# A change to a kernel

A Trainium2 kernel in raw Bass. Each change is traced through the code before it is run; then its result is given, and at the end why.

## The inputs

From the reference program:

~~~python
D_MODEL = 1024
BATCH = 1
SEQ = 512
DEPTH = 2
DEC_BATCH = 1
DEC_SEQ = 2048
PAST_LEN = 128
H_A = 6
HEAD_A = 64
A_W = H_A * HEAD_A
LORA_W = 64
LORA_A = 64
DECAY_SCALE = math.exp(-0.5)
H_B = 6
D_NOPE = 64
D_ROPE = 32
D_QK = D_NOPE + D_ROPE
D_V = 64
B_W = H_B * D_V
Q_RANK = 192
KV_RANK = 128
ROPE_THETA = 10000.0
Q_BLOCK = 128
C_GROUPS = 4
C_W = 256
C_GW = C_W // C_GROUPS
CHUNK = 128
D_MIX = A_W + B_W + C_W
CONV_W = 3
A_CONV_COLS = 3 * A_W + 2 * LORA_W + 2 * LORA_A
IN_COLS = A_CONV_COLS + A_W + Q_RANK + KV_RANK + D_ROPE + B_W + 3 * C_W
NORM_EPS = 1e-6
GN_EPS = 64e-5
kernel_name = "hybrid_rwkv7_mla_gmlp_encoder"
_drawn_inputs = setup_inputs
def setup_inputs(seed: int = 0) -> dict:
    key = jax.random.key(seed)
    ks = jax.random.split(key, 32)
    n = lambda i, shape: jax.random.normal(ks[i], shape, jnp.float32)
    D = D_MODEL
    conv_base = jnp.array([0.25, 1.0, 0.25], jnp.float32)[None, :, None]
    return {
        'x_prompt': n(0, (BATCH, SEQ, D)),
        'x_sample': n(1, (DEC_BATCH, DEC_SEQ, D)),
        'c_prompt': n(2, (BATCH, D)),
        'c_sample': n(3, (DEC_BATCH, D)),
        'norm_w': 1.0 + 0.02 * n(4, (DEPTH, D)),
        'ada_w': n(5, (DEPTH, D, 3 * D)) * (0.5 * D ** -0.5),
        'ada_b': 0.1 * n(6, (DEPTH, 3 * D)),
        'w_in': n(7, (DEPTH, D, IN_COLS)) * D ** -0.5,
        'conv_a': conv_base + 0.1 * n(8, (DEPTH, CONV_W, A_CONV_COLS)),
        'decay_w0': 0.5 * n(9, (DEPTH, 2, A_W)),
        'decay_up': n(10, (DEPTH, 2, LORA_W, A_W)) * (0.5 * LORA_W ** -0.5),
        'iclr_a0': 0.5 * n(11, (DEPTH, 2, A_W)),
        'iclr_up': n(12, (DEPTH, 2, LORA_A, A_W)) * (0.5 * LORA_A ** -0.5),
        'k_k': 0.85 + 0.05 * n(13, (DEPTH, A_W)),
        'k_a': 1.0 + 0.05 * n(14, (DEPTH, A_W)),
        'r_k': 0.1 * n(15, (DEPTH, H_A, HEAD_A)),
        'gn_w': 1.0 + 0.02 * n(16, (DEPTH, A_W)),
        'gn_b': 0.02 * n(17, (DEPTH, A_W)),
        'q_norm_w': 1.0 + 0.02 * n(18, (DEPTH, Q_RANK)),
        'w_uq': n(19, (DEPTH, Q_RANK, H_B * D_QK)) * Q_RANK ** -0.5,
        'kv_norm_w': 1.0 + 0.02 * n(20, (DEPTH, KV_RANK)),
        'w_ukv': n(21, (DEPTH, KV_RANK, H_B * (D_NOPE + D_V))) * KV_RANK ** -0.5,
        'qk_q_norm_w': 1.0 + 0.02 * n(22, (DEPTH, D_QK)),
        'qk_k_norm_w': 1.0 + 0.02 * n(23, (DEPTH, D_QK)),
        'sgu_ln_w': 1.0 + 0.02 * n(24, (DEPTH, C_W)),
        'sgu_ln_b': 0.02 * n(25, (DEPTH, C_W)),
        'w_s': n(26, (DEPTH, C_GROUPS, CHUNK, CHUNK)) * (0.5 * CHUNK ** -0.5),
        'b_s': 1.0 + 0.1 * n(27, (DEPTH, C_GROUPS, CHUNK)),
        'w_out': n(28, (DEPTH, D_MIX, D)) * D_MIX ** -0.5,
    }
def setup_inputs(seed=0):
    import zlib
    import numpy as np
    out = dict(_drawn_inputs(seed))
    spreads = {}
    factors = {'norm_w': 3.784,
     'decay_up': 3.206,
     'k_k': 200.0,
     'k_a': 3.819,
     'gn_w': 187.608,
     'gn_b': 190.743,
     'q_norm_w': 26.461,
     'w_uq': 3.477,
     'kv_norm_w': 29.683,
     'qk_q_norm_w': 29.965,
     'qk_k_norm_w': 27.729,
     'sgu_ln_w': 52.528,
     'sgu_ln_b': 48.112,
     'b_s': 12.842}
    for name, (base, spread) in spreads.items():
        noise = np.random.default_rng([zlib.crc32(name.encode()), seed]).standard_normal(out[name].shape)
        drawn = base * np.exp(spread * noise) if base else spread * noise
        out[name] = __import__('jax').numpy.asarray(drawn.astype(out[name].dtype))
    for name, factor in factors.items():
        out[name] = (out[name] * factor).astype(out[name].dtype)
    return out
~~~

## The kernel

This version passes the check below. Parts that the changes do not touch are left out, as marked.

~~~python
import itertools
import math
from contextlib import ExitStack, contextmanager
import numpy as np
import concourse.bass as bass
from concourse import mybir
F32 = mybir.dt.float32
ALU = mybir.AluOpType
ACT = mybir.ActivationFunctionType
AX = mybir.AxisListType
P = 128
D = 1024
KD = D // P
T0, T1 = 512, 2048
T = T0 + T1
G = 512
NG = T // G
TPG = G // P
NT = T // P
LAYERS = 2
HA, DH = 6, 64
BA = HA * DH // P
CH = 64
NCONV = 11
# ... lines 25 to 27 left out
HB, DQK, DN, DR, DV = 6, 96, 64, 32, 64
QR, KVR = 192, 128
CW, CG, CGW = 256, 4, 64
Z_CQ, Z_CKV, Z_KR, Z_GB, Z_U, Z_V, Z_GC, WT = 0, 192, 320, 352, 736, 992, 1248, 1504
SUB = 32
SCW = BA * 4 * CH
# ... lines 34 to 41 stand in the diff
    def __init__(self, banks=8, base=0):
        self.order, self.at, self.n, self.banks, self.base = [], {}, {"act": 0, "dve": 0}, banks, base
    def add(self, label, engine):
        self.n[engine] += 1
        self.at[label] = len(self.order)
        self.order.append((engine, self.n[engine]))
    def bank(self, label):
        return self.base + self.at[label] % self.banks
# ... lines 50 to 58 left out
def stage(nc, names):
    with ExitStack() as ctx:
        sems = [ctx.enter_context(nc.semaphore(f"{n}_{next(STAGES)}")) for n in names.split()]
        with nc.Block() as block:
            yield (block, *sems)
        for s in sems:
            nc.sync.sem_clear(s)
        nc.all_engine_barrier()
class Chain:
    def __init__(self, eng, sem):
        self.eng, self.sem, self.n = eng, sem, 0
    def link(self, ins):
        self.n += 1
        ins.then_inc(self.sem, 1)
        return self.n
    def wait(self, n=None):
        self.eng.wait_ge(self.sem, self.n if n is None else n)
def build(nc, d):
    ctx = ExitStack()
    with ctx:
# ... lines 79 to 85 stand in the diff
        eps = sb("eps", [P, 4])
        ident = kc[:, K_ID:K_ID + P]
        sems = [dict(nc=nc, d=d, ps=ps, kc=kc, col=cols[l], amod=amod, eps=eps, ident=ident) for l in range(LAYERS)]
        wt_in = ctx.enter_context(nc.semaphore("wt_in"))
        wtb_in = ctx.enter_context(nc.semaphore("wtb_in"))
# ... lines 91 to 130 left out
def modulation_products(pe, ps, ada, sg, k):
    for b in range(2):
        for c in range(2):
            at = 512 * (2 * b + c)
            last = pe.matmul(ps[64 * c:64 * c + 2, BANK_M + b, :], sg[:, k, :], ada[:, at:at + 512], start=(k == 0), stop=(k == KD - 1))
    return last
def modulation_turned(pe, ps, rows, ident):
    for b in range(2):
        for m in range(4):
            for c in range(2):
                half, at = slice(64 * c, 64 * c + 2), 2 * (4 * b + m)
                last = pe.transpose(ps[:, BANK_M + c, at:at + 2], rows[half, 512 * b + m * P:512 * b + (m + 1) * P], ident[half, 64 * c:64 * c + 2])
    return last
def modulation_columns(v, ps, col, amod, summed):
    made = ps[:, BANK_M:BANK_M + 2, 0:16].rearrange("p c (b m s) -> p b s c m", b=2, s=2)
    column = lambda at: col[:, at:at + KD].rearrange("p (c m) -> p c m", c=2).unsqueeze(1).to_broadcast([P, 2, 2, 4])
    scale, shift = (amod[:, :, n, :].rearrange("p s (c m) -> p s c m", c=2) for n in range(2))
# ... lines 148 to 151 left out
def feature_projection(l, wf_a, wf_b, wt_a, wt_in, wtb_in, hT0, h0_in, go, g_sent, st, src0, xc0, cols, sg, nc, d, ps, kc, col, amod, eps, ident):
    NS, NO, NA = 4, 4, 6
    NPAIR, HN, HK = NFB // 2, G // 2, KD // 2
# ... lines 155 to 166 left out
    with ExitStack() as ctx:
        def sb(name, shape):
            return ctx.enter_context(nc.sbuf_tensor(f"feat{l}_" + name, shape, F32))
# ... lines 170 to 185 left out
        with stage(nc, "x_in zeroed square_sums roots normed turned_in modulated copied c11 combined products sums t_made edges centre tapped conv kept0 kept1 o0 o1 o2 o3 first0 first1 first2 first3 "
# ... lines 187 to 278 left out
            def _(p):
                def root(g):
# ... lines 281 to 285 left out
                    p.tensor_tensor(ss[:, 2, :], ss[:, 1, :], eps[:, 0:1].to_broadcast([P, TPG]), ALU.pow).then_inc(roots, 1)
                def weight_sums(n):
# ... lines 288 to 296 left out
                    p.tensor_tensor(S[:, 0, :, :], block_(1, 0), block_(1, 1), ALU.add).then_inc(sums, 1)
                    p.wait_ge(sums, 4 * n + 1)
                    p.tensor_tensor(S[:, 1, :, :], S[:, 0, :, :], block_(0, 0), ALU.subtract).then_inc(sums, 1)
                    p.tensor_tensor(S[:, 2, :, :], block_(0, 0), block_(1, 0), ALU.subtract).then_inc(sums, 1)
                    p.wait_ge(sums, 4 * n + 2)
                    p.tensor_tensor(S[:, 3, :, :], block_(0, 1), S[:, 1, :, :], ALU.subtract).then_inc(sums, 1)
                def edge(g, m):
                    n = NCONV * g + m
                    output_whole(p, g, m)
                    if g == 0 and m == 0:
                        p.wait_ge(zeroed, 1)
# ... lines 308 to 312 left out
                    p.tensor_copy(carry[:, (g + 1) % 2, m, :], z[n % NS][:, G:G + 2]).then_inc(edges, 1)
# ... lines 314 to 328 left out
            def _(a):
                def square(g, j):
# ... lines 331 to 333 left out
                    else:
                        a.wait_ge(first[j], 16)
                    if g or j:
                        a.wait_ge(square_sums, TPG * g + j)
                    a.activation(squares, x[:, j, :], ACT.Square, accum_out=ss[:, 0, j:j + 1]).then_inc(square_sums, 1)
                def middle(g, m):
                    n = NCONV * g + m
                    a.wait_ge(edges, n + 1)
                    if n >= NO:
                        a.wait_ge(o_sent[n % NO], 16 * (n // NO))
                    a.activation(co[n % NO][:, 0:width(g)], z[n % NS][:, 1:1 + width(g)], ACT.Copy,
                                 scale=col[:, C_CONV + NCONV + m:C_CONV + NCONV + m + 1]).then_inc(centre, 1)
                if l == 0:
# ... lines 347 to 353 stand in the diff
                if l == 0:
                    a.wait_ge(c_in, 16 * (1 + LAYERS))
                    a.activation(sg[:, :, :], ct[:, :, :], ACT.Silu).then_inc(silu, 1)
                for j in range(TPG):
                    square(0, j)
                if l == 0:
                    a.wait_ge(made, 1)
                    for b in range(2):
                        a.activation(mrows[64:66, 512 * b:512 * (b + 1)], ps[64:66, BANK_M + b, :], ACT.Copy).then_inc(rows_s, 1)
                for n in range(NG * NPAIR + 1):
                    g, i = divmod(n, NPAIR)
                    if n < NG * NPAIR:
# ... lines 366 to 368 left out
                        a.activation(u[n % 2][:, :], ps[:, BANK_A, 0:HN], ACT.Copy).then_inc(copied, 1)
# ... lines 370 to 374 left out
                    if n < NG * NPAIR:
                        a.wait_ge(products, made_by_pe(n, p2))
                        output_free(a, g, 2 * i)
                        a.activation(output(g, 2 * i)[:, 0:HN], ps[:, BANK_A, 0:HN], ACT.Copy).then_inc(c11, 1)
# ... lines 379 to 382 left out
            def _(v):
                def normalise(g):
                    v.wait_ge(roots, 2 * g + 2)
                    for j in range(TPG):
                        v.tensor_scalar(x[:, j, :], x[:, j, :], ss[:, 2, j:j + 1], None, ALU.mult).then_inc(normed, 1)
# ... lines 388 to 406 left out
                def side_taps(g, m):
                    n = NCONV * g + m
                    out, src, w = co[n % NO], z[n % NS], width(g)
                    before, after = (col[:, C_CONV + t * NCONV + m:C_CONV + t * NCONV + m + 1] for t in (0, 2))
                    v.wait_ge(centre, n + 1)
                    if g == T0 // G:
                        v.scalar_tensor_tensor(out[:, 0:1], src[:, 0:1], before, out[:, 0:1], ALU.mult, ALU.add)
                        v.scalar_tensor_tensor(out[:, 2:w], src[:, 2:w], before, out[:, 2:w], ALU.mult, ALU.add).then_inc(tapped, 1)
# ... lines 415 to 483 left out
                def turn(g, k):
                    b = h_bank(g, k)
                    if g:
                        pe.wait_ge(modulated, KD * g + k - 3)
                        if k == 3 and g in (2, 3):
                            pe.wait_ge(gate_s, g - 1)
                    if k == 0:
                        pe.wait_ge(normed, TPG * (g + 1))
                    for j in range(TPG):
                        last = pe.transpose(ps[:, b, j * P:(j + 1) * P], x[:, j, k * P:(k + 1) * P], ident)
                    last.then_inc(turned_in, 1)
# ... lines 495 to 562 left out
    HALF = (slice(0, CH), slice(CH, P))
# ... lines 564 to 567 left out
    PT = len(pieces) // NT
# ... lines 569 to 595 left out
        def sb(name, shape):
            return ctx.enter_context(nc.sbuf_tensor(f"prep{l}_" + name, shape, F32))
# ... lines 598 to 780 left out
                def turn(g):
                    a.wait_ge(solved, g + 1)
                    a.activation(M[:, :, :].rearrange("p c (h i) -> p c h i", h=2), Z[:, :, :].rearrange("p i (h c) -> p c h i", h=2), ACT.Copy).then_inc(turned, 1)
# ... lines 784 to 1059 left out
def rwkv_scan(l, piece_sent, zb, rope, z0_in, step0, rows0_in, blocks0_in, nc, d, ps, kc, col, amod, eps, ident):
    NH2 = 2 * HB
    HALF = (slice(0, CH), slice(CH, P))
# ... lines 1063 to 1079 left out
        T = [[("T", nxt, m)] if more else [] for m in range(BA)]
        A = [[("A", nxt, m)] if more else [] for m in range(BA)]
        turn = [[("QK", q - 1, n)] if q else [] for n in range(2)]
# ... lines 1083 to 1095 left out
    at, emptied_by, bank_of, bank_before = {}, {}, {}, {}
# ... lines 1097 to 1108 left out
        at[u] = number[u]
# ... lines 1110 to 1117 left out
    with ExitStack() as ctx:
        def sb(name, shape):
            return ctx.enter_context(nc.sbuf_tensor(f"scan{l}_" + name, shape, F32))
# ... lines 1121 to 1125 left out
        X = [sb(f"X{n}", [P, 2, HA, SUB]) for n in range(2)]
# ... lines 1127 to 1132 left out
        S = [sb(f"S{n}", [P, 2, BA, CH]) for n in range(4)]
# ... lines 1134 to 1143 left out
        va = sb("va", [P, HB, DV + 1])
# ... lines 1145 to 1150 left out
        with stage(nc, "zeroed loaded rows_in0 rows_in1 rows_in2 blocks_in0 blocks_in1 z_in0 z_in1 filled act_out dve_out spread ends_in pend_m "
# ... lines 1152 to 1471 left out
            def _(pe):
                pe.wait_ge(zeroed, 3)
                for u in order:
# ... lines 1475 to 1510 left out
                    elif name == "XT":
                        wait_for(pe, "Y", q)
                        for h in range(HA):
                            for s in range(2):
                                for p in range(2):
                                    into, rows, cols_ = off_block(s, p)
# ... lines 1517 to 1531 left out
                    elif name == "W1":
                        for e in range(2):
                            for m in range(BA):
                                for o in range(2):
                                    for p in range(2):
                                        c0 = CH * (BA * e + m)
                                        last = pe.matmul(ps[HALF[o], b0 + p, c0:c0 + CH], t[HALF[p], e, m, p, HALF[o]], XT[q % 2][HALF[p], p ^ e, BA * o + m, :], start=True, stop=True)
                    elif name == "U":
# ... lines 1540 to 1544 left out
                        for m in range(BA):
                            for e in range(2):
                                at_ = 1 if s ^ e == 0 else 7
                                c0 = CH * (BA * e + m)
# ... lines 1549 to 1582 left out
                    elif name == "QK":
                        (n,) = rest
                        pe.wait_ge(rotated, q + 1)
                        for h in range(HB):
                            last = pe.transpose(ps[0:DQK, b0 + h // 3, (h % 3) * P:(h % 3 + 1) * P], qks[q % 2][:, HB * n + h, :], ident)
                    last.then_inc(filled, 1)
def mla_attention(l, late, late_in, qk, odd_out, tile0, tile0_in, last_head_sent, nc, d, ps, kc, col, amod, eps, ident):
# ... lines 1590 to 1624 stand in the diff
            return g - GROUPS if h else None
        n = (GROUPS - 1) * h + k - 1 - 2
        return None if n < 0 else GROUPS * (n // (GROUPS - 1)) + n % (GROUPS - 1) + 1
    with ExitStack() as ctx:
# ... lines 1629 to 1686 stand in the diff
                        sp.dma_start(oa0[:, e, :], d["oa"][e * T:e * T + P, :]).then_inc(tile0_in, 16)
                    sp.dma_start(z0, d["zt"][0:P, Z_GB:WT]).then_inc(tile0_in, 16)
                    sp.dma_start(x0, (d["x"] if l == 0 else d["xs"])[0:P, :]).then_inc(tile0_in, 16)
                    sp.dma_start(gn, d["gn"][:, 0:G].rearrange("(m p) t -> p m t", p=P)).then_inc(tile0_in, 16)
# ... lines 1691 to 1718 stand in the diff
                        last_head_sent if h == HB - 1 else sent[h % 2], 16)
                sp.wait_ge(late_in, 48 * (l + 1))
                sp.wait_ge(sent0, 16 * ((HB + 1) // 2))
# ... lines 1722 to 1898 stand in the diff
    BW = HB * DV
    wo, ws, ln = late
    residual_of, result_to = d["x"] if l == 0 else d["xs"], d["out"] if l == LAYERS - 1 else d["xs"]
    order = []
    for n in range(NT):
# ... lines 1904 to 1906 left out
        if n + 1 < NT:
# ... lines 1908 to 1912 left out
    with ExitStack() as ctx:
        def sb(name, shape):
            return ctx.enter_context(nc.sbuf_tensor(f"fin{l}_" + name, shape, F32))
# ... lines 1916 to 1930 left out
        with stage(nc, "in0 in1 in2 in3 rest0 rest1 rest2 rest3 gates silu yb_s filled act_out dve_out stats rsv lnd yc_s cent squared vars rsn ya_s added chain sent0 sent1 sent2 sent3 "
# ... lines 1932 to 1935 left out
            arrived, rest, sent = (in0, in1, in2, in3), (rest0, rest1, rest2, rest3), (sent0, sent1, sent2, sent3)
# ... lines 1937 to 1941 left out
            def wait_own(eng, n):
                if n == 0:
                    eng.wait_ge(tile0_in, 16 * 8 * (l + 1))
                else:
                    eng.wait_ge(arrived[n % TPG], 48 * (n // TPG + (n % TPG > 0)))
# ... lines 1947 to 1949 left out
            def _(sp):
                def load_own(n):
                    b = n % TPG
                    rows = slice(n * P, (n + 1) * P)
                    sp.dma_start(oa[b][:, 0, :], d["oa"][rows, :]).then_inc(arrived[b], 16)
                    sp.dma_start(oa[b][:, 1, :], d["oa"][T + n * P:T + (n + 1) * P, :]).then_inc(arrived[b], 16)
                    sp.dma_start(z[b][:, :], d["zt"][rows, Z_GB:WT]).then_inc(arrived[b], 16)
                    sp.dma_start(x[b][:, :], residual_of[rows, :]).then_inc(rest[b], 16)
# ... lines 1958 to 1986 left out
                def turned_out(u):
                    name, n = u
                    b0, nb = (3, 3) if name == "yb" else (6, 2)
                    a.wait_ge(filled, uses.ready(u))
                    a.activation(yT[n % TPG][:, b0:b0 + nb, :].rearrange("p b t -> p (b t)"), ps[:, uses.bank(u), 0:nb * P], ACT.Copy).then_inc(act_out, 1)
# ... lines 1992 to 2013 left out
            def _(v):
# ... lines 2015 to 2084 left out
                for n in range(NT):
# ... lines 2086 to 2101 left out
                    if more and n == FIRST + KD:
                        v.wait_ge(turned, 1)
                        modulation_columns(v, ps, cols[l + 1], amod, amod_s)
            @block.tensor
            def _(pe):
# ... lines 2107 to 2116 left out
                for u in order:
# ... lines 2118 to 2126 left out
                    elif name == "p":
# ... lines 2128 to 2138 left out
                        if more and c[0] == 0 and n == FIRST + KD:
                            last.then_inc(filled, 1)
                            pe.wait_ge(rows_s, 4)
                            modulation_turned(pe, ps, mrows, ident).then_inc(turned, 1)
                            continue
                    else:
                        turn, first, nb, ready = {"yb": (ob[j], 0, 3, yb_s), "ya": (oa[j][:, 0, :], 0, 3, ya_s), "yc": (z[j], V_, 2, yc_s)}[name]
                        pe.wait_ge(ready, n + 1)
                        for m in range(nb):
                            last = pe.transpose(b[:, m * P:(m + 1) * P], turn[:, first + m * P:first + (m + 1) * P], ident)
                    last.then_inc(filled, 1)
def shape_constants():
    a, b = np.arange(P)[:, None], np.arange(P)[None, :]
    chunk = a // CH == b // CH
# ... lines 2153 to 2158 stand in the diff
        forward = (half ^ s) == 0
        strict, incl, over = (np.where(forward, x, y) for x, y in ((j < i, j > i), (j <= i, j >= i), (j >= i, j <= i)))
        strict_v, incl_v = (np.where(forward, y, x) for x, y in ((j < i, j > i), (j <= i, j >= i)))
        for q, m in enumerate((np.where(half == 0, incl, incl_v), strict, strict_v, np.where(half == 0, incl_v, incl))):
            k[:, K_MA + 256 * s + q * CH:K_MA + 256 * s + (q + 1) * CH] = m
        k[:, K_KX + CH * s:K_KX + CH * (s + 1)] = over & same
        k[:, K_KX + CH * (2 + s):K_KX + CH * (3 + s)] = incl & same
    c, r = np.arange(SUB)[None, :], j % SUB
    k[:, K_BX:K_BX + SUB] = np.where(j < SUB, r >= c, r <= c)
# ... lines 2168 to 2178 left out
def kernel(**i):
# ... lines 2180 to 2182 left out
    L = LAYERS
# ... lines 2184 to 2188 left out
    consts, rope = shape_constants()
# ... lines 2190 to 2194 left out
    rows = np.concatenate([a["ada_b"], a["qk_q_norm_w"], a["qk_k_norm_w"],
# ... lines 2196 to 2222 left out
~~~

## The check

Each version is built for the chip and then run in the instruction-level simulator with its race detector on. The run must end, and the outputs must be finite and agree with the reference within bounds. A version can fail by a data race, a semaphore race, a deadlock, NaN or inf, wrong values, a read of memory that it has not written, or a refusal by the build. The simulator fills memory that was never written with NaN and refuses most reads of bytes that still belong to an earlier tile. The race detector takes semaphore waits and drains, with what follows from them, as order. Queue order serves between TensorE's matmuls and transposes, except in the row-tile case below; on another engine it does not order a compute instruction's write after an earlier compute instruction's read, whatever the distance. It also counts as data races, when nothing orders them, two engines on one PSUM bank and 32-partition quadrant, reads included; two matmuls from different row tiles of one tiling mode into one bank and quadrant; and two Pool instructions in which different Q7 cores both read or both write the same 16 partitions, the cores being counted from each operand's start partition. A wait on an engine's compute instruction covers its earlier compute instructions. Most reads of SBUF or PSUM bytes last written under another tensor's name are refused, padding included.

## Change 1, to the kernel above

~~~diff
--- before.py
+++ after.py
@@ -34,8 +34,8 @@
 C_NORM, C_CONV, C_W0, C_A0, C_KK, C_KA, C_RK, C_GNW, C_GNB, C_QN, C_KVN, C_BS, C_QKW, C_ADAB, C_ALL = np.cumsum(
     [0, 8, 33, 6, 6, 3, 3, 3, 3, 3, 2, 1, 4, 2, 16]).tolist()
 R_ADAB, R_QKW, R_LNW, R_LNB, R_ALL = np.cumsum([0, 3 * D, 2 * DQK, CW, CW]).tolist()
-K_ID, K_BD, K_MA, K_KX, K_BX, K_RST, K_HS, K_HT, K_ALL = np.cumsum(
-    [0, 128, 128, 512, 4 * CH, SUB, 512, BA * (32 * (BA - 1) + HA), P]).tolist()
+K_ID, K_BD, K_MA, K_KX, K_BX, K_RST, K_HS, K_HT, K_Q, K_I2, K_ALL = np.cumsum(
+    [0, 128, 128, 512, 4 * CH, SUB, 512, BA * (32 * (BA - 1) + HA), P, SUB, DV]).tolist()
 def slot_of(kind, parity):
     return ((3, 2, 0, 1), (0, 1, 3, 2))[parity % 2][kind]
 class Uses:
@@ -79,7 +79,7 @@
         def sb(name, shape, c=ctx):
             return c.enter_context(nc.sbuf_tensor(name, shape, F32))
         ps = ctx.enter_context(nc.psum_tensor("ps", [P, 8, 512], F32))
-        kc = sb("kc", [P, K_ALL])
+        kc = sb("kc", [P, K_Q])
         cols = [sb(f"col{l}", [P, C_ALL]) for l in range(LAYERS)]
         sg = sb("sg", [P, KD, 2])
         amod = sb("amod", [P, 2, 2, KD])
@@ -347,7 +347,7 @@
                     a.dma_start(ct[:, :, :], d["c"]).then_inc(c_in, 16)
                     for n in range(LAYERS):
                         a.dma_start(cols[n][:, :], d["cols"][n * P:(n + 1) * P, :]).then_inc(c_in, 16)
-                    a.dma_start(kc[:, :], d["consts"]).then_inc(consts_in, 16)
+                    a.dma_start(kc[:, :], d["consts"][:, 0:K_Q]).then_inc(consts_in, 16)
                 for c in range(2):
                     n0 = R_ADAB + 2 * D + 512 * c
                     a.dma_start(gb[64 * c:64 * c + 2, :], d["rows"][l:l + 1, n0:n0 + 512].to_broadcast([2, 512])).then_inc(bias_in, 16)
@@ -1590,35 +1590,33 @@
     SCALE = DQK ** -0.5
     NSLOT = 1 + T1 // P
     GROUPS = 1 + T1 // G
-    KB1 = T1 // P
+    KB0, KB1 = T0 // P, T1 // P
+    NPART = P // SUB
     slots = [(h, s) for h in range(HB) for s in range(NSLOT)]
     NS = len(slots)
-    BANK_T, BANK_O, BANK_F = 4, 6, 7
-    HALF = (slice(0, DN), slice(DN, P))
-    STRIP = [slice(DR * n, DR * (n + 1)) for n in range(4)]
-    KEYS = (0, 2, 1, 3)
+    NCH = 2 * NS
+    BANK_O, BANK_F = 6, 7
+    F_SUM, F_TURN = TPG * DV, TPG * DV + 8
     LAST_IN_WO = HB - 2 + HB % 2
-    def group_of(n):
-        h, s = slots[n]
+    def group_of(m):
+        h, s = slots[m // 2]
         return GROUPS * h + (1 + (s - 1) // TPG if s else 0)
-    last_slot = {group_of(n): n for n in range(NS)}
-    exp_count = []
-    for h, s in slots:
-        done = exp_count[-1][-1] if exp_count else 0
-        exp_count.append([done + 1 + c if s == 0 else done + 1 + c // 2 for c in range(4)])
-    pairs = [(g, i) for g in range(GROUPS * HB) for i in range(2 if g % GROUPS == 0 else KB1 // 2)]
+    def units_of(m):
+        return 2 * TPG if slots[m // 2][1] == 0 else 2
+    last_chunk = {group_of(m): m for m in range(NCH)}
+    pairs = [(g, i) for g in range(GROUPS * HB) for i in range(KB0 // 2 if g % GROUPS == 0 else KB1 // 2)]
     due, at = [], 0
     while at < len(pairs):
-        n, now = len(due), []
-        while at < len(pairs) and len(now) < 2 and last_slot[pairs[at][0]] <= n - 2:
+        m, now = len(due), []
+        if last_chunk[pairs[at][0]] <= m - 3:
             now.append(pairs[at])
             at += 1
         due.append(now)
     def final_pair(u):
         g, i = u
-        return i == (1 if g % GROUPS == 0 else KB1 // 2 - 1)
-    def summed_in(n):
-        return [g for g, i in due[n] if final_pair((g, i))] if 0 <= n < len(due) else []
+        return i == (KB0 // 2 - 1 if g % GROUPS == 0 else KB1 // 2 - 1)
+    def summed_in(m):
+        return [g for g, i in due[m] if final_pair((g, i))] if 0 <= m < len(due) else []
     def buffer_user_before(g):
         h, k = divmod(g, GROUPS)
         if k == 0:
@@ -1629,58 +1627,39 @@
         def sb(name, shape):
             return ctx.enter_context(nc.sbuf_tensor(f"att{l}_" + name, shape, F32))
         heads_in = (late[0][:, :, :].rearrange("p k n -> p (k n)"), qk[:, :])
-        first = sb("first", [DQK, 2, T0])
-        Q_N, Q_R, K_N, K_R = 0, T, 2 * T, 2 * T + T0 + 2 * G
-        Vs = [sb(f"V{b}", [P, NT, DV + 1]) for b in range(2)]
+        Q0, K0 = 0, T
+        Vs = [sb(f"V{b}", [P, NT, DV]) for b in range(2)]
         outs = [sb("out0", [P, NT, DV]), odd_out]
-        pr = sb("pr", [P, 2, 4 * G])
-        PTp = sb("PTp", [P, TPG, G])
+        pr = sb("pr", [P, 4, 2 * G])
+        PTp = sb("PTp", [P, KB0, G])
         PTs = [sb(f"PT{b}", [P, KB1, G]) for b in range(2)]
         oT = sb("oT", [P, 2, G])
-        halves = sb("halves", [P, TPG, DV])
-        mx = sb("mx", [P, 2, 4])
-        nb = sb("nb", [P, 2, 4])
-        sums = sb("sums", [P, 2, GROUPS, TPG, 2])
-        rec = sb("rec", [P, 2, TPG])
+        mx = sb("mx", [P, 2, 2 * TPG])
+        mr = sb("mr", [P, 2, SUB])
+        nb = sb("nb", [P, 2, 2 * TPG])
+        sums = sb("sums", [P, 2, GROUPS, TPG, NPART])
+        rec = sb("rec", [P, TPG])
+        fold = sb("fold", [P, K_ALL - K_Q])
         def turned_to(g):
             h, k = divmod(g, GROUPS)
             return PTs[((GROUPS - 1) * h + k - 1) % 2] if k else PTp
-        def evict_target(n, x):
-            h, s = slots[n]
-            if s == 0:
-                return PTp[:, 0:TPG, x * P:(x + 1) * P]
-            j = (s - 1) % TPG
-            return turned_to(group_of(n))[:, TPG * x:TPG * (x + 1), j * P:(j + 1) * P]
-        bank = lambda b: ps[:, b, :].rearrange("p (j c) -> p j c", c=P)
-        with stage(nc, "in0 in1 first_in second_in v_in0 v_in1 scored maxed exps turned act_t dve_t summed o_out o_turned normed sent0 sent1 zeroed chain") as (
-                block, in0, in1, first_in, second_in, v_in0, v_in1, scored, maxed, exps, turned, act_t, dve_t, summed, o_out, o_turned, normed, sent0, sent1, zeroed, chain):
+        def banks_of(m):
+            return 2 * (m % 3)
+        with stage(nc, "in0 in1 first_in second_in v_in0 v_in1 scored maxed max_turned crossed spread negated exps flipped summed o_out o_turned normed sent0 sent1 zeroed fold_in chain") as (
+                block, in0, in1, first_in, second_in, v_in0, v_in1, scored, maxed, max_turned, crossed, spread, negated, exps, flipped, summed, o_out, o_turned, normed, sent0, sent1, zeroed, fold_in, chain):
             arrived, v_in, sent = (in0, in1), (v_in0, v_in1), (sent0, sent1)
             @block.sync
             def _(sp):
                 def load_queries(h, c0, c1, sem):
-                    w, rows = heads_in[h % 2], d["qkt"][h * DQK:(h + 1) * DQK, c0:c1]
-                    for r in HALF:
-                        sp.dma_start(w[r, Q_N + c0:Q_N + c1], rows[0:DN, :]).then_inc(sem, 16)
-                    for r in STRIP:
-                        sp.dma_start(w[r, Q_R + c0:Q_R + c1], rows[DN:DQK, :]).then_inc(sem, 16)
-                def load_first_keys(h, sem):
-                    w, rows = heads_in[h % 2], d["qkt"][(HB + h) * DQK:(HB + h + 1) * DQK, 0:T0]
-                    for r in HALF:
-                        sp.dma_start(w[r, K_N:K_N + T0], rows[0:DN, :]).then_inc(sem, 16)
-                    for r in STRIP:
-                        sp.dma_start(w[r, K_R:K_R + T0], rows[DN:DQK, :]).then_inc(sem, 16)
-                def load_keys(h, sem):
-                    w, rows = heads_in[h % 2], d["qkt"][(HB + h) * DQK:(HB + h + 1) * DQK, T0:T]
-                    for n, r in enumerate(HALF):
-                        sp.dma_start(w[r, K_N + T0:K_R], rows[0:DN, 2 * G * n:2 * G * (n + 1)]).then_inc(sem, 16)
-                    for n, r in enumerate(STRIP):
-                        sp.dma_start(w[r, K_R + T0:K_R + T0 + G], rows[DN:DQK, G * n:G * (n + 1)]).then_inc(sem, 16)
-                def load_head(h, sem):
-                    load_queries(h, 0, T, sem)
-                    load_first_keys(h, sem)
-                    load_keys(h, sem)
+                    sp.dma_start(heads_in[h % 2][0:DQK, Q0 + c0:Q0 + c1], d["qkt"][h * DQK:(h + 1) * DQK, c0:c1]).then_inc(sem, 16)
+                def load_keys(h, c0, c1, sem):
+                    sp.dma_start(heads_in[h % 2][0:DQK, K0 + c0:K0 + c1], d["qkt"][(HB + h) * DQK:(HB + h + 1) * DQK, c0:c1]).then_inc(sem, 16)
                 def load_v(h):
-                    sp.dma_start(Vs[h % 2][:, :, :], d["va"].rearrange("(n p) c -> p n c", p=P)[:, :, h * (DV + 1):(h + 1) * (DV + 1)]).then_inc(v_in[h % 2], 16)
+                    for c in range(NPART):
+                        r = slice(SUB * c, SUB * (c + 1))
+                        for n0, n1, t0, keys in ((0, KB0, 0, T0 // NPART), (KB0, NT, T0, T1 // NPART)):
+                            rows = d["va"][t0 + keys * c:t0 + keys * (c + 1), h * (DV + 1):h * (DV + 1) + DV]
+                            sp.dma_start(Vs[h % 2][r, n0:n1, :], rows.rearrange("(n p) c -> p n c", p=SUB)).then_inc(v_in[h % 2], 16)
                 def load_tile0():
                     oa0, z0, x0, gn, bn, gate = tile0
                     for e in range(2):
@@ -1691,28 +1670,31 @@
                     sp.dma_start(bn, d["bn"][:, 0:G].rearrange("(m p) t -> p m t", p=P)).then_inc(tile0_in, 16)
                     for s in range(2):
                         sp.dma_start(gate[:, s, :], d["gate"][s:s + 1, :].to_broadcast([P, D])).then_inc(tile0_in, 16)
-                for n in range(2):
-                    sp.dma_start(first[:, n, :], d["qkt"][HB * DQK * n:HB * DQK * n + DQK, 0:T0]).then_inc(first_in, 16)
+                load_queries(0, 0, T0, first_in)
+                load_keys(0, 0, T0, first_in)
+                load_keys(0, T0, T, second_in)
                 load_queries(0, T0, T0 + G, second_in)
-                load_keys(0, second_in)
                 load_queries(0, T0 + G, T, arrived[0])
+                sp.dma_start(fold[:, :], d["consts"][:, K_Q:K_ALL]).then_inc(fold_in, 16)
                 load_v(0)
-                load_head(1, arrived[1])
+                load_queries(1, 0, T, arrived[1])
+                load_keys(1, 0, T, arrived[1])
                 load_v(1)
                 wo, ws, ln = late
                 sp.dma_start(ws[:, :, :], d["w_s"][l * P:(l + 1) * P, :].rearrange("p (g n) -> p g n", g=CG)).then_inc(late_in, 16)
                 sp.dma_start(ln[:, :, :].rearrange("p a n -> p (a n)"), d["rows"][l:l + 1, R_LNW:R_LNW + 2 * CW].to_broadcast([P, 2 * CW])).then_inc(late_in, 16)
                 for h in range(HB):
                     if h + 2 < HB:
-                        sp.wait_ge(scored, 4 * NSLOT * (h + 1))
+                        sp.wait_ge(scored, 2 * NSLOT * (h + 1))
+                        load_queries(h + 2, 0, T, arrived[h % 2])
+                        load_keys(h + 2, 0, T, arrived[h % 2])
                         sp.wait_ge(summed, GROUPS * (h + 1))
-                        load_head(h + 2, arrived[h % 2])
                         load_v(h + 2)
                     if h == LAST_IN_WO:
-                        sp.wait_ge(scored, 4 * NSLOT * (h + 1))
+                        sp.wait_ge(scored, 2 * NSLOT * (h + 1))
                         sp.dma_start(wo[:, :, :], d["w_out"][:, l * KD:(l + 1) * KD, :]).then_inc(late_in, 16)
                     if h == HB - 1:
-                        sp.wait_ge(scored, 4 * NSLOT * HB)
+                        sp.wait_ge(scored, 2 * NSLOT * HB)
                         load_tile0()
                     sp.wait_ge(normed, GROUPS * (h + 1))
                     sp.dma_start(d["ob"].rearrange("(n p) c -> p n c", p=P)[:, :, h * DV:(h + 1) * DV], outs[h % 2][:, :, :]).then_inc(
@@ -1722,177 +1704,147 @@
                 sp.wait_ge(sent1, 16 * (HB // 2 - 1))
             @block.tensor
             def _(pe):
-                def scores(n):
-                    h, s = slots[n]
+                def scores(m):
+                    h, s = slots[m // 2]
                     w = heads_in[h % 2]
-                    if h == 0 and s == 0:
+                    if m == 0:
                         pe.wait_ge(first_in, 32)
-                        for c in range(4):
-                            pe.matmul(ps[:, c, :], first[:, 0, c * P:(c + 1) * P], first[:, 1, :], start=True, stop=True).then_inc(scored, 1)
-                        return
-                    if h == 0 and s == 1:
-                        pe.wait_ge(second_in, 16 * 12)
-                    if s == (1 + TPG if h == 0 else 0):
-                        pe.wait_ge(arrived[h % 2], 16 * 18 * (h // 2 + 1) - (16 * 12 if h % 2 == 0 else 0))
-                    def freed(c):
-                        if n:
-                            pe.wait_ge(exps, exp_count[n - 1][c])
-                    def rows64(c):
-                        t, k0 = (c, 0) if s == 0 else (TPG - 1 + s, T0 + G * (KEYS[c] % 2))
-                        q, k = w[HALF[c % 2], Q_N + t * P:Q_N + (t + 1) * P], w[HALF[c % 2], K_N + k0:K_N + k0 + G]
-                        return pe.matmul(ps[:, c, :], q, k, start=(c < 2), stop=(c >= 2))
-                    def rows32(c):
-                        t, k0 = (c, 0) if s == 0 else (TPG - 1 + s, T0)
-                        r = STRIP[KEYS[c]]
-                        return pe.matmul(ps[:, c, :], w[r, Q_R + t * P:Q_R + (t + 1) * P], w[r, K_R + k0:K_R + k0 + G], start=(c >= 2), stop=(c < 2))
-                    for c in range(2):
-                        freed(c)
-                        rows64(c)
-                    for c in range(4):
-                        if c >= 2:
-                            freed(c)
-                        last = rows32(c)
-                        if c < 2:
-                            last.then_inc(scored, 1)
-                    for c in range(2, 4):
-                        rows64(c).then_inc(scored, 1)
-                def turn(n, x):
-                    pe.wait_ge(exps, exp_count[n][x])
-                    if 2 * n + x // 2:
-                        pe.wait_ge(dve_t if x % 2 else act_t, 2 * n + x // 2)
-                    for k in range(TPG):
-                        last = pe.transpose(ps[:, BANK_T + x % 2, k * P:(k + 1) * P],
-                                            pr[:, n % 2, (TPG * x + k) * P:(TPG * x + k + 1) * P], ident)
-                    last.then_inc(turned, 1)
+                    if m == 2:
+                        pe.wait_ge(second_in, 32)
+                    if m % 2 == 0 and s == (1 + TPG if h == 0 else 0):
+                        pe.wait_ge(arrived[h % 2], 32 * (h // 2 + 1) - (16 if h % 2 == 0 else 0))
+                    if m >= 3:
+                        pe.wait_ge(exps, m - 2)
+                    for b in range(2):
+                        bank_ = banks_of(m) + b
+                        for u in range(TPG) if s == 0 else [2 * (m % 2) + b]:
+                            t, keys = (2 * (m % 2) + b, T0 // NPART) if s == 0 else (TPG - 1 + s, T1 // NPART)
+                            q = Q0 + t * P + SUB * u
+                            into = slice(keys * u, keys * (u + 1)) if s == 0 else slice(0, keys)
+                            for c in range(NPART):
+                                k = K0 + (0 if s == 0 else T0) + keys * c
+                                last = pe.matmul(ps[SUB * c:SUB * (c + 1), bank_, into], w[0:DQK, q:q + SUB], w[0:DQK, k:k + keys], start=True, stop=True)
+                    last.then_inc(scored, 1)
+                def turn_max(m):
+                    pe.wait_ge(maxed, m + 1)
+                    n = units_of(m)
+                    pe.transpose(ps[0:n, BANK_F, F_TURN:F_TURN + P], mx[:, m % 2, 0:n], ident).then_inc(max_turned, 1)
+                def spread_max(m):
+                    pe.wait_ge(crossed, m + 1)
+                    n, at_ = units_of(m), F_TURN + P + 8 * (m % 2)
+                    for c in range(NPART):
+                        last = pe.matmul(ps[SUB * c:SUB * (c + 1), BANK_F, at_:at_ + n], mr[:, m % 2, :], ident[:, 0:n], start=True, stop=True)
+                    last.then_inc(spread, 1)
                 def weigh(g, i):
                     h, k = divmod(g, GROUPS)
                     if i == 0:
                         if k == 0:
-                            pe.wait_ge(v_in[h % 2], 16 * (h // 2 + 1))
-                        pe.wait_ge(act_t, 2 * (last_slot[g] + 1))
-                        pe.wait_ge(dve_t, 2 * (last_slot[g] + 1))
+                            pe.wait_ge(v_in[h % 2], 16 * 2 * NPART * (h // 2 + 1))
+                        pe.wait_ge(flipped, last_chunk[g] + 1)
                         if g:
                             pe.wait_ge(o_out, g)
                     V, PT = Vs[h % 2], turned_to(g)
                     for half in range(2):
                         kb = 2 * i + half
-                        last = pe.matmul(ps[DV * half:DV * half + DV, BANK_O, :], V[:, TPG + TPG * KEYS[kb // TPG] + kb % TPG if k else kb, 0:DV], PT[:, kb, :],
-                                         start=(i == 0), stop=final_pair((g, i)))
+                        for x in range(2):
+                            r = DV * half + SUB * x
+                            last = pe.matmul(ps[r:r + SUB, BANK_O, :], V[:, KB0 + kb if k else kb, SUB * x:SUB * (x + 1)], PT[:, kb, :],
+                                             start=(i == 0), stop=final_pair((g, i)))
                     if final_pair((g, i)):
                         last.then_inc(summed, 1)
                 def turn_out(g):
+                    h, k = divmod(g, GROUPS)
                     pe.wait_ge(o_out, g + 1)
                     if g:
                         pe.wait_ge(normed, g)
+                    else:
+                        pe.wait_ge(fold_in, 16)
+                    for u in range(NPART):
+                        pe.matmul(ps[SUB * u:SUB * (u + 1), BANK_F, F_SUM:F_SUM + TPG], fold[:, 0:SUB], sums[:, h % 2, k, :, u], start=True, stop=True)
                     for j in range(TPG):
-                        last = pe.transpose(ps[:, BANK_F, j * P:(j + 1) * P], oT[:, g % 2, j * P:(j + 1) * P], ident)
+                        last = pe.matmul(ps[:, BANK_F, j * DV:(j + 1) * DV], oT[:, g % 2, j * P:(j + 1) * P], fold[:, SUB:SUB + DV], start=True, stop=True)
                     last.then_inc(o_turned, 1)
-                for n in range(len(due) + 1):
-                    now = due[n] if n < len(due) else []
-                    if n < NS:
-                        scores(n)
-                    turns = 1 <= n <= NS
-                    if turns:
-                        turn(n - 1, 0)
-                    for g in summed_in(n - 1):
+                pe.wait_ge(zeroed, 4)
+                for m in range(len(due) + 1):
+                    if m < NCH:
+                        scores(m)
+                    if 1 <= m <= NCH:
+                        turn_max(m - 1)
+                    for g in summed_in(m - 1):
                         turn_out(g)
-                    if turns:
-                        turn(n - 1, 1)
-                    for u in now:
+                    for u in due[m] if m < len(due) else []:
                         weigh(*u)
-                    if turns:
-                        turn(n - 1, 2)
-                        turn(n - 1, 3)
+                    if 1 <= m <= NCH:
+                        spread_max(m - 1)
             @block.scalar
             def _(a):
-                def exponentials(n, half):
-                    h, s = slots[n]
-                    g = group_of(n) % GROUPS
-                    if half == 0:
-                        a.wait_ge(maxed, n + 1)
-                        if n >= 2:
-                            a.wait_ge(turned, 4 * (n - 1))
-                    if s == 0:
-                        for j in range(2 * half, 2 * half + 2):
-                            a.activation(pr[:, n % 2, j * G:(j + 1) * G], ps[:, j, :], ACT.Exp, bias=nb[:, n % 2, j:j + 1], scale=SCALE,
-                                         accum_out=sums[:, h % 2, 0, j, 0:1]).then_inc(exps, 1)
-                    else:
-                        a.activation(pr[:, n % 2, 2 * half * G:2 * (half + 1) * G], ps[:, 2 * half:2 * half + 2, :].rearrange("p b n -> p (b n)"),
-                                     ACT.Exp, bias=nb[:, n % 2, 0:1], scale=SCALE,
-                                     accum_out=sums[:, h % 2, g, (s - 1) % TPG, half:half + 1]).then_inc(exps, 1)
-                def turned_out(n, x):
-                    before = buffer_user_before(group_of(n))
-                    if before is not None:
-                        a.wait_ge(summed, before + 1)
-                    a.wait_ge(turned, 4 * n + x + 1)
-                    a.activation(evict_target(n, x), bank(BANK_T), ACT.Copy).then_inc(act_t, 1)
-                for n in range(len(due)):
-                    turns = 1 <= n <= NS
-                    if n == 0:
-                        a.wait_ge(zeroed, 2)
-                    if turns:
-                        turned_out(n - 1, 0)
-                    if n < NS:
-                        exponentials(n, 0)
-                    if n < NS:
-                        exponentials(n, 1)
-                    if turns:
-                        turned_out(n - 1, 2)
-                    for g in summed_in(n):
+                def exponentials(m):
+                    h, s = slots[m // 2]
+                    k, n, b0 = group_of(m) % GROUPS, units_of(m), banks_of(m)
+                    at_ = F_TURN + P + 8 * (m % 2)
+                    a.wait_ge(spread, m + 1)
+                    a.activation(nb[:, m % 2, 0:n], ps[:, BANK_F, at_:at_ + n], ACT.Copy, scale=-SCALE).then_inc(negated, 1)
+                    if m >= 4:
+                        a.wait_ge(flipped, m - 3)
+                    a.wait_ge(negated, m + 1)
+                    w = 2 * G // n
+                    for i in range(n):
+                        j, u = (2 * (m % 2) + i // NPART, i % NPART) if s == 0 else ((s - 1) % TPG, 2 * (m % 2) + i)
+                        last = a.activation(pr[:, m % 4, w * i:w * (i + 1)], ps[:, b0 + w * i // G, w * i % G:w * i % G + w], ACT.Exp,
+                                            bias=nb[:, m % 2, i:i + 1], scale=SCALE, accum_out=sums[:, h % 2, k, j, u:u + 1])
+                    last.then_inc(exps, 1)
+                a.wait_ge(zeroed, 4)
+                for m in range(2, len(due) + 2):
+                    for g in summed_in(m - 1):
                         a.wait_ge(summed, g + 1)
                         if g >= 2:
                             a.wait_ge(o_turned, g - 1)
                         a.activation(oT[:, g % 2, :], ps[:, BANK_O, :], ACT.Copy).then_inc(o_out, 1)
+                    if m - 2 < NCH:
+                        exponentials(m - 2)
             @block.vector
             def _(v):
                 ch = Chain(v, chain)
                 for b in range(2):
                     v.memset(sums[:, b, :, :, :], 0.0).then_inc(zeroed, 1)
-                def maxima(n):
-                    h, s = slots[n]
-                    if s == 0:
-                        v.wait_ge(scored, 4 * n + 4)
-                        ch.link(v.tensor_reduce(mx[:, n % 2, :], ps[:, 0:4, :], AX.X, ALU.max))
-                        ch.wait()
-                        v.tensor_scalar(nb[:, n % 2, :], mx[:, n % 2, :], -SCALE, None, ALU.mult).then_inc(maxed, 1)
-                    else:
-                        for half in range(2):
-                            v.wait_ge(scored, 4 * n + 2 * half + 2)
-                            ch.link(v.tensor_reduce(mx[:, n % 2, half:half + 1], ps[:, 2 * half:2 * half + 2, :].rearrange("p b n -> p (b n)"), AX.X, ALU.max))
-                        ch.wait()
-                        v.tensor_scalar(nb[:, n % 2, 0:1], mx[:, n % 2, 0:1], mx[:, n % 2, 1:2], -SCALE, ALU.max, ALU.mult).then_inc(maxed, 1)
-                def turned_out(n, x):
-                    before = buffer_user_before(group_of(n))
+                v.memset(mr[:, :, :], 0.0).then_inc(zeroed, 1)
+                v.memset(mx[:, :, :], 0.0).then_inc(zeroed, 1)
+                def maxima(m):
+                    n, b0 = units_of(m), banks_of(m)
+                    v.wait_ge(scored, m + 1)
+                    v.tensor_reduce(mx[:, m % 2, 0:n], ps[:, b0:b0 + 2, :].rearrange("p b (u k) -> p (b u) k", u=n // 2), AX.X, ALU.max).then_inc(maxed, 1)
+                def cross_maxima(m):
+                    n = units_of(m)
+                    v.wait_ge(max_turned, m + 1)
+                    v.tensor_reduce(mr[0:n, m % 2, :], ps[0:n, BANK_F, F_TURN:F_TURN + P].rearrange("n (c q) -> n q c", c=NPART), AX.X, ALU.max).then_inc(crossed, 1)
+                def flip(m):
+                    h, s = slots[m // 2]
+                    g, n = group_of(m), units_of(m)
+                    before = buffer_user_before(g)
                     if before is not None:
                         v.wait_ge(summed, before + 1)
-                    v.wait_ge(turned, 4 * n + x + 1)
-                    v.tensor_copy(evict_target(n, x), bank(BANK_T + 1)).then_inc(dve_t, 1)
+                    v.wait_ge(exps, m + 1)
+                    c0 = 2 * P * (m % 2) if s == 0 else P * ((s - 1) % TPG) + 2 * SUB * (m % 2)
+                    into = turned_to(g)[:, :, c0:c0 + SUB * n].rearrange("p k (u q) -> p u k q", q=SUB)
+                    v.transpose(into, pr[:, m % 4, :].rearrange("p (u k q) -> p u k q", u=n, q=SUB)).then_inc(flipped, 1)
                 def normalise(g):
                     h, k = divmod(g, GROUPS)
-                    v.wait_ge(exps, exp_count[last_slot[g]][3])
-                    ch.link(v.tensor_tensor(rec[:, 0, :], sums[:, h % 2, k, :, 0], sums[:, h % 2, k, :, 1], ALU.add))
-                    ch.wait()
-                    ch.link(v.reciprocal(rec[:, 1, :], rec[:, 0, :]))
                     v.wait_ge(o_turned, g + 1)
-                    b = ps[:, BANK_F, :].rearrange("p (j c) -> p j c", c=P)
-                    ch.link(v.tensor_copy(halves[:, :, :], b[:, :, 0:DV]))
-                    ch.wait()
-                    ch.link(v.tensor_tensor(halves[:, :, :], b[:, :, DV:P], halves[:, :, :], ALU.add))
+                    ch.link(v.reciprocal(rec[:, :], ps[:, BANK_F, F_SUM:F_SUM + TPG]))
                     ch.wait()
                     if h >= 2 and k == 0:
                         v.wait_ge(sent[h % 2], 16 * (h // 2))
-                    v.tensor_tensor(outs[h % 2][:, TPG * k:TPG * (k + 1), :], halves[:, :, :],
-                                    rec[:, 1, :].unsqueeze(2).to_broadcast([P, TPG, DV]), ALU.mult).then_inc(normed, 1)
-                for n in range(len(due) + 1):
-                    turns = 1 <= n <= NS
-                    if n < NS:
-                        maxima(n)
-                    if turns:
-                        turned_out(n - 1, 1)
-                    for g in summed_in(n - 1):
+                    v.tensor_tensor(outs[h % 2][:, TPG * k:TPG * (k + 1), :], ps[:, BANK_F, 0:TPG * DV].rearrange("p (j c) -> p j c", c=DV),
+                                    rec[:, :].unsqueeze(2).to_broadcast([P, TPG, DV]), ALU.mult).then_inc(normed, 1)
+                for m in range(len(due) + 1):
+                    if 1 <= m <= NCH:
+                        cross_maxima(m - 1)
+                    if m < NCH:
+                        maxima(m)
+                    for g in summed_in(m - 1):
                         normalise(g)
-                    if turns:
-                        turned_out(n - 1, 3)
+                    if 2 <= m < NCH + 2:
+                        flip(m - 2)
 def out_projection(l, late, late_in, tile0, tile0_in, last_head_sent, odd_out, cols, sg, nc, d, ps, kc, col, amod, eps, ident):
     ZW = WT - Z_GB
     U_, V_, GC_ = Z_U - Z_GB, Z_V - Z_GB, Z_GC - Z_GB
@@ -2153,6 +2105,8 @@
     k = np.zeros((P, K_ALL), np.float32)
     k[:, K_ID:K_ID + P] = a == b
     k[:, K_BD:K_BD + P] = chunk
+    k[:, K_Q:K_Q + SUB] = a % SUB == np.arange(SUB)[None, :]
+    k[:, K_I2:K_I2 + DV] = a % DV == np.arange(DV)[None, :]
     half, j, i = a // CH, a % CH, np.arange(CH)[None, :]
     same = j // SUB == i // SUB
     for s in range(2):
~~~

### Trace

1. Hunks in order.
- Constants: `K_Q` (32 columns) and `K_I2` (64) are appended; `K_ALL` grows by 96.
- `kc` is now `[P, K_Q]`, and its DMA reads `consts[:, 0:K_Q]`.
- Bookkeeping: chunk index m = 0..203 (NSLOT 17, NS 102, NCH 204); one pair per step, due when `last_chunk <= m - 3`; `BANK_O` 6, `BANK_F` 7, `F_SUM` 256, `F_TURN` 264.
- Buffers: `first` and `halves` go; `Vs` has 64 columns; `pr` [P,4,1024]; `mx`, `nb` [P,2,8]; new `mr`, `fold`; score banks `2*(m%3)`; new semaphores `max_turned crossed spread negated flipped fold_in`.
- Sync: one DMA per query or key load, eight per V load, a `fold` load, new waits.
- TensorE: `scores`, `turn_max`, `spread_max`, `weigh`, `turn_out`.
- ScalarE: `exponentials`, `oT` copy.
- VectorE: memsets, `maxima`, `cross_maxima`, `flip`, `normalise`.
- `shape_constants` fills the two new blocks.

2. Constants and space. `kc` still ends where the old `K_ALL` ended. `fold[:, 0:32]` is `a % 32 == i` and `fold[:, 32:96]` is `a % 64 == i`; the first read follows `pe.wait_ge(fold_in, 16)` at g = 0. `pr` is 4096 floats as before; `first` (4 KiB) and `halves` leave, so the stage shrinks.

3. Load counts. `first_in` gets two DMAs, wait 32. `second_in` gets two, wait 32 at m = 2. `arrived[0]` gets 16 for head 0 (wait 32−16 = 16 at s = 5), then 48 for head 2 (64−16). `arrived[1]`: 32, 64, 96. `v_in`: 8 DMAs give 128 = 16·2·4. Reload of head h+2 follows `scored >= 34(h+1)`, which is every score chunk of head h. All counts agree.

4. Schedule by hand. Group 0 holds m = 0, 1, so `last_chunk[0]` = 1; pairs (0,0), (0,1) fall at m = 4, 5, and `summed_in(5)` = [0]. Group 1 holds m = 2..9; its pairs fall at m = 12..19. Group 4 ends at 33, pairs at 36..43; group 5 ends at 35, pairs 44, 45; group 6 ends at 43, pairs from 46. A head has 2 + 32 = 34 pairs and 34 chunks, so the pace holds; group 29 ends at 203, pairs 206..213.

5. Can the waits close a cycle? TensorE step m needs `exps >= m-2` (exponentials(m−3), needing spread_max(m−3) from step m−2), `maxed >= m` (VectorE step m−1) and `crossed >= m` (head of VectorE step m, needing turn_max(m−1) of the same step). `weigh(0,0)` at step 4 needs `flipped >= 2`: flip(1) in VectorE step 3 needs exps ≥ 2, from spread_max(1) in TensorE step 2. `turn_out(0)` at step 6 needs `o_out >= 1`: ScalarE step 6 follows exponentials(3), needing spread_max(3) from step 4, and `summed >= 1` from step 5. `normalise(0)` sits in VectorE step 6 after maxima(6), whose scores precede `turn_out`. flip of group 3 (m = 18, VectorE step 20) needs group 1 summed at step 19. Every arrow points backwards; no cycle appears.

6. Score banks. scores(m) overwrites the banks of m−3 after `exps >= m-2`; maxima(m−3) precedes those exponentials through maxed, max_turned, crossed, spread, negated. maxima(m) and exponentials(m−1) or (m−2) use different bank pairs. The four column tiles write partitions 32c with K = 96 from partition 0, one row tile. This closes.

7. Bank 7 now carries five regions: output columns 0..255, sums 256..259, turned maxima 264..391, spread maxima 392..407. The Trainium skill, "PSUM — Partial Sum Buffer", states that two engines on one bank and quadrant collide even at disjoint columns, reads included; the check counts it likewise. The accesses in the first trips:
- TensorE step 1: `pe.transpose(ps[0:n, BANK_F, F_TURN:...])` for chunk 0, quadrant 0; later spread_max(0) writes all four quadrants and raises `spread` to 1.
- ScalarE step 2: `a.wait_ge(spread, m + 1)`, then `a.activation(nb[...], ps[:, BANK_F, at_:at_ + n], ACT.Copy, ...)` reads bank 7, all quadrants, and raises `negated` to 1.
- TensorE step 2: scores(2) waits only `second_in`, since `m >= 3` is false. turn_max(1) waits `maxed >= 2` and writes bank 7, partitions 0..7.

Is turn_max(1) ordered after ScalarE's read? `maxed` = 2 comes from maxima(1) in VectorE step 1, which waited on `max_turned >= 1` and `scored >= 2`, both TensorE. Neither TensorE nor VectorE waits on `negated`; only ScalarE does. The reverse order fails too: ScalarE waited for `spread >= 1`, raised before turn_max(1) is issued. A TensorE write and a ScalarE read of bank 7, quadrant 0, are unordered.

8. Does it persist? At step m below 204, turn_max(m−1) is preceded by `exps >= m-2`, covering ScalarE through chunk m−3, and by VectorE's flip(m−4) in step m−2, less still; at m = 204 no scores run, and less is covered. The `nb` copy for chunk m−2 reads bank 7 after spread_max(m−2), the last TensorE work of step m−1. At m = 100 the copy for chunk 98 meets turn_max(99); at m = 204 the copy for 202 meets turn_max(203). cross_maxima(m−1) on VectorE reads the same quadrant, and before it VectorE has seen only `exps >= m-2`, so it is unordered with that copy as well. The conflict recurs on every chunk.

9. More on bank 7. normalise(0) in VectorE step 6 reads it after `o_turned >= 1`; spread_max(5) follows `turn_out(0)` and waits `crossed >= 6`, raised earlier in that VectorE step, before normalise. That write is unordered with the reciprocal and the multiply: a second bank conflict, met later. All bank 7 matmuls are `start=True, stop=True`, so written-bits do no harm.

10. Legality and first reads. `v.transpose` takes SBUF to SBUF, 128 partitions, 1024 elements as [u,k,q]: for s = 0, 8×4×32 on both sides; otherwise 2×16×32 on both. The Trainium skill, "VectorE: DVE Perf Modes", says this transpose works in 32×32 blocks, which the layout expects; whether the builder takes a strided 4-D output the Trainium skill does not say. spread_max reads all 128 partitions of `mr`; the memset writes them, behind `pe.wait_ge(zeroed, 4)`. After chunks with n = 8, rows 2..7 stay finite and meet zeros of `ident[:, 0:2]`. Each VectorE instruction has at most one PSUM input. Whether 5120 columns fit `qk` rests on left-out lines; the old layout reached further.

11. Values. Partition 32c+q holds query q against key part c; after the flip partition 32c+p of block k is key keys·c+32k+p, matching `load_v`'s `(n p)` rows. `fold[:, 0:32]` sums the four parts per query into quadrant u, and `fold[:, 32:96]` adds the two halves of `oT`. `weigh` starts each quadrant once at i = 0. The arithmetic agrees with the old path. `sums` is read by turn_out(g) after `flipped`, hence after `exps`.

12. Weighing. Counts, cycles and values close. A build refusal of the new transpose forms is possible but not shown by any printed line. The bank 7 conflict of step 7 lacks an ordering on every schedule and arises at chunks 0 and 1, ahead of the normalise conflict of step 9. The expected first failure is a data race on PSUM bank 7 between ScalarE's `nb` copy and turn_max.

Verdict before the run: it fails with a data race (chance of passing: 3 in 100).

### Result

The version failed with a data race.

~~~text
PsumBankConflict: PSUM bank conflict (core 0): PE WRITE(ps) and the earlier Activation READ(ps) both use PSUM bank 7, partitions 0-31, and nothing orders them: the earlier instruction is Activation instruction #940 and engine PE is only synchronized with Activation instructions through #939.
Prior Instruction I-22732 : ACT Activation wait:S[spread_129]>=1 out=[dt.float32@att0_nb_set:[[16, 128], [1, 8]]] in=[dt.float32@ps_set+3976:[[4096, 128], [1, 8]], 0, -0.10206207261596575, 0] func=ActivationFunctionType.Copy  update:S[negated_130]++1
Current Instruction I-18072 :  PE Matmult wait:S[maxed_126]>=2 out=[dt.float32@ps_set+3848:[[4096, 8], [1, 128]]] in=[dt.float32@kc_set:[[1906, 128], [1, 128]], dt.float32@att0_mx_set+8:[[16, 128], [1, 8]]] start_tensor_calc=True stop_tensor_calc=True is_transpose=True tile_size=(128, 32) tile_position=(0, 0)  update:S[max_turned_127]++1
~~~

## Trying a fix

Step 7 found it: Activation #940 is the `nb` copy of chunk 0 and the PE transpose is `turn_max(1)`. The repair must order TensorE behind all bank 7 readers: `negated` here, `normed` for step 9's, and `crossed` before `turn_out`, where `cross_maxima(m - 1)` may still read.

~~~diff
--- before.py
+++ after.py
@@ -1728,4 +1728,6 @@
                 def turn_max(m):
                     pe.wait_ge(maxed, m + 1)
+                    if m:
+                        pe.wait_ge(negated, m)
                     n = units_of(m)
                     pe.transpose(ps[0:n, BANK_F, F_TURN:F_TURN + P], mx[:, m % 2, 0:n], ident).then_inc(max_turned, 1)
@@ -1772,8 +1774,11 @@
                         turn_max(m - 1)
                     for g in summed_in(m - 1):
+                        pe.wait_ge(crossed, min(m, NCH))
                         turn_out(g)
                     for u in due[m] if m < len(due) else []:
                         weigh(*u)
                     if 1 <= m <= NCH:
+                        for g in summed_in(m - 1):
+                            pe.wait_ge(normed, g + 1)
                         spread_max(m - 1)
             @block.scalar
~~~

Each TensorE write to bank 7 now follows the `nb` copy, `cross_maxima` or `normalise` that read it before. `negated >= m` comes from the spread of the previous step, and `crossed` and `normed` need only TensorE work issued earlier in the same step, so no cycle appears. No space changes. The remaining risk is what the first fault hid: the values from the strided 32-by-32 `v.transpose`, or a hazard over left-out lines. A pass is more likely than not. Chance of passing: 77 in 100.

The patched version passed the check.

The run confirms that the three kinds of wait together clear the check; it tests none alone, and the patched version was not run on a chip. The patch cures the fault by ordering the accesses themselves. It gives up the overlap of `normalise(g)` with `spread_max(m - 1)`. The `crossed` wait in steps 206 and 214 is redundant, since `spread_max(203)` already waited for 204.

## Why change 1 failed

The rule comes from the check and the Trainium skill, "PSUM — Partial Sum Buffer": two engines may not use one bank and quadrant unordered, even at disjoint columns. Before the change bank 7 served, in this stage, only turn_out and normalise, ordered by `o_turned` and `normed`. A chip would be harmed where the accesses overlap in time: status 1004 and wrong data in colliding reads, here the exponent bias.

The trace in hindsight. Step 7 decided it. Its "five regions" holds only if the two 8-column slots of the spread maxima are counted apart; it lists four column ranges.

Step 8 overstates with "The conflict recurs on every chunk": it covers the copies of chunks 0..202, 203 of 204. No turn_max follows the copy for chunk 203, and the next bank 7 write, turn_out(28), waits on an `o_out` raised after it.

Step 9's conflict follows from the code, and it extends to the next step: turn_max(6) waits on `maxed >= 7`, which VectorE raises before normalise(0). The trace missed more pairs. spread_max(m−1) writes all quadrants of bank 7 with no order against the `nb` copy of chunk m−2, and normalise(0) has none against the `nb` copies of chunks 4 and 5. Two further pairs involve turn_out(0): in TensorE step 6 it waits on `o_out >= 1`, which ScalarE raises before the `nb` copy of chunk 4, and nothing orders it after cross_maxima(5). In the patched version the `negated` wait of turn_max(5) covers the first of these two and the `crossed` wait the second.

Step 10 rested on left-out lines for the size of `qk` and left the strided 4-D `v.transpose` open. The patched version keeps both unchanged, which settles them and step 11's values for the build and simulator only.

To carry over. When a change packs several small results into one PSUM bank, list every engine's access to that bank and quadrant in loop order, and check that every two accesses by different engines, reads included, are ordered by a wait or a chain of waits; disjoint columns give no protection.
